# A change to a kernel

A Trainium2 kernel in raw Bass. Each change is traced through the code before it is run; then its result is given, and at the end why.

## The inputs

From the reference program:

~~~python
D_MODEL = 1024
BATCH = 1
SEQ = 1024
DEPTH = 2
DEC_BATCH = 1
DEC_SEQ = 32
PAST_LEN = 256
CHUNK = 64
Q_BLOCK = 128
N_A = (DEPTH + 1) // 2
N_B = DEPTH - N_A
PLE_DIM = 256
EPS = 1e-6
NEG = -1e30
H_A = 16
Q_RANK = 512
KV_RANK = 256
QK_NOPE = 64
QK_ROPE = 32
V_DIM = 64
ROPE_THETA = 10000.0
MLA_SCALE = (QK_NOPE + QK_ROPE) ** -0.5
H_B = 16
KV_H_B = 4
HD_B = 64
G_B = H_B // KV_H_B
FOX_SCALE = HD_B ** -0.5
FORGET_BIAS = 3.0
D_FF = ((8 * D_MODEL + 3 * 256 - 1) // (3 * 256)) * 256
kernel_name = "yoco_mla_fox_streaming_step"
_drawn_inputs = setup_inputs
def setup_inputs(seed: int = 0) -> dict:
    key = jax.random.key(seed)
    ks = iter(jax.random.split(key, 48))
    def nrm(shape, scale=1.0):
        return scale * jax.random.normal(next(ks), shape, jnp.float32)
    def gain(shape):
        return 1.0 + 0.05 * nrm(shape)
    d = D_MODEL
    return {
        "x_prompt": nrm((BATCH, SEQ, d)),
        "x_sample": nrm((DEC_BATCH, DEC_SEQ, d)),
        "p_prompt": nrm((DEPTH, BATCH, SEQ, PLE_DIM)),
        "p_sample": nrm((DEPTH, DEC_BATCH, DEC_SEQ, PLE_DIM)),
        "cache_ckv": nrm((N_A, DEC_BATCH, PAST_LEN, KV_RANK)),
        "cache_kr": nrm((N_A, DEC_BATCH, PAST_LEN, QK_ROPE)),
        "cache_k": nrm((DEC_BATCH, PAST_LEN, KV_H_B, HD_B)),
        "cache_v": nrm((DEC_BATCH, PAST_LEN, KV_H_B, HD_B)),
        "cache_logf": jax.nn.log_sigmoid(FORGET_BIAS + nrm((DEC_BATCH, PAST_LEN, H_B))),
        "w_dq": nrm((N_A, d, Q_RANK), d ** -0.5),
        "g_q": gain((N_A, Q_RANK)),
        "w_uq": nrm((N_A, Q_RANK, H_A * (QK_NOPE + QK_ROPE)), Q_RANK ** -0.5),
        "w_dkv": nrm((N_A, d, KV_RANK + QK_ROPE), d ** -0.5),
        "g_kv": gain((N_A, KV_RANK)),
        "w_uk": nrm((N_A, KV_RANK, H_A, QK_NOPE), KV_RANK ** -0.5),
        "w_uv": nrm((N_A, KV_RANK, H_A, V_DIM), KV_RANK ** -0.5),
        "w_oa": nrm((N_A, H_A * V_DIM, d), (H_A * V_DIM) ** -0.5),
        "g_shared": gain((d,)),
        "w_kb": nrm((d, KV_H_B * HD_B), d ** -0.5),
        "w_vb": nrm((d, KV_H_B * HD_B), d ** -0.5),
        "w_f": nrm((d, H_B), d ** -0.5),
        "b_f": FORGET_BIAS + 0.5 * nrm((H_B,)),
        "w_qb": nrm((N_B, d, H_B * HD_B), d ** -0.5),
        "w_ob": nrm((N_B, H_B * HD_B, d), (H_B * HD_B) ** -0.5),
        "g_mix_pre": gain((DEPTH, d)),
        "g_mix_post": gain((DEPTH, d)),
        "g_ffn_pre": gain((DEPTH, d)),
        "g_ffn_post": gain((DEPTH, d)),
        "w_gate": nrm((DEPTH, d, D_FF), d ** -0.5),
        "w_up": nrm((DEPTH, d, D_FF), d ** -0.5),
        "w_down": nrm((DEPTH, D_FF, d), D_FF ** -0.5),
        "w_ple": nrm((DEPTH, PLE_DIM, d), PLE_DIM ** -0.5),
        "g_ple_gate": gain((DEPTH, d)),
        "w_ple_gate": nrm((DEPTH, d, d), d ** -0.5),
        "g_ple_post": gain((DEPTH, d)),
    }
def setup_inputs(seed=0):
    import zlib
    import numpy as np
    out = dict(_drawn_inputs(seed))
    spreads = {}
    factors = {'g_ple_gate': 4.271}
    for name, (base, spread) in spreads.items():
        noise = np.random.default_rng([zlib.crc32(name.encode()), seed]).standard_normal(out[name].shape)
        drawn = base * np.exp(spread * noise) if base else spread * noise
        out[name] = __import__('jax').numpy.asarray(drawn.astype(out[name].dtype))
    for name, factor in factors.items():
        out[name] = (out[name] * factor).astype(out[name].dtype)
    return out
~~~

## The kernel

This version passes the check below. Parts that the changes do not touch are left out, as marked.

~~~python
from contextlib import ExitStack
import concourse.bass as bass
from concourse import mybir
F32 = mybir.dt.float32
F32R = mybir.dt.float32r
ACT = mybir.ActivationFunctionType
ALU = mybir.AluOpType
AX = mybir.AxisListType
P = 128
D = 1024
KD = D // P
SEQ, DEC, PAST = 1024, 32, 256
T = SEQ + DEC
TK = T + PAST
NB = 3
TB = T // NB
KB = 4
TKB = TK // KB
KT = (TK + P - 1) // P
H = 16
Q_RANK, KV_RANK, NOPE, ROPE, VD = 512, 256, 64, 32, 64
KVH, HD = 4, 64
# ... lines 23 to 28 left out
UW = 1024
# ... lines 30 to 43 left out
    at = SLOTS.get(name) or SLOTS.get(name[:2])
    return at[u] if at else u % 2
def unit_places():
    first, used, gained, uses = {}, {}, {}, {}
    at, use, gain = 0, [0, 0, 0], [0, 0, 0]
    for name, n, g in LIN:
        first[name], used[name], gained[name] = at, list(use), list(gain)
# ... lines 51 to 63 left out
for _n, _c in GROUPS:
# ... lines 65 to 67 left out
SB, NS = TB // 4, 4
# ... lines 69 to 96 left out
for _s in ("s2", "s3", "s4", "s5", "s6", "s7"):
    SQUARES += [((_s, "post", b), m) for m, b in PLACES] if _s in LIN_OUT else in_turn(_s, "post")
    if _s in ALTERNATE:
# ... lines 100 to 102 left out
SQ_AT = {x: n + 1 for n, x in enumerate(SQUARES)}
# ... lines 104 to 113 left out
        ADD_AT[_x] = (_e, 1 + sum(v[0] == _e for v in ADD_AT.values()))
        RINGS[ring_of(_x[0])].append(_x)
RING_AT = {x: n for r in RINGS.values() for n, x in enumerate(r)}
ORDER = [7, 6, 0, 1, 5, 4, 2, 8, 3]
STEPS = len(ORDER)
PAIR = 2 * STEPS
# ... lines 120 to 131 stand in the diff
OUT_PARTS = sorted([(4, 5, 6, 7), (8,), (0, 1, 2, 3)], key=lambda _t: max(ORDER.index(_i) for _i in _t))
OUT_AFTER = {max(_t, key=ORDER.index): _p for _p, _t in enumerate(OUT_PARTS)}
PART_OF = {_i: _p for _p, _t in enumerate(OUT_PARTS) for _i in _t}
def score_banks(s):
    i = ORDER[s % STEPS]
    return range(S_BANK[i], S_BANK[i] + (KEYS[i] + 511) // 512)
def banks_before(s):
    return next(t for t in range(s - 1, s - STEPS - 1, -1) if set(score_banks(t)) & set(score_banks(s)))
def part_needed(tile, hp):
    if tile != min(OUT_PARTS[PART_OF[tile]], key=ORDER.index):
        return None
# ... lines 143 to 154 stand in the diff
    return p % TURN_SLOTS if p < whole else p - 2 * HC + TURN_SLOTS
def slot_before(c):
    return next(b for b in range(c - 1, c - 2 * HC - 1, -1) if turn_slot(b) == turn_slot(c))
D_AT = [16 + (9 * d) // 2 for d in range(24)]
D_AT1 = [40 + 4 * d for d in range(24)]
D_AT2 = [8 + (7 * d) // 2 for d in range(24)]
# ... lines 161 to 166 left out
def group_at(name, u, b):
    if name in ("dkv", "kr"):
# ... lines 169 to 181 left out
def build_program(nc, io):
    with ExitStack() as ctx:
        base = (nc.sbuf_base + 31) // 32 * 32
        end = nc.sbuf_usable_end
        def at(name, shape, dt, offset):
            n = 4
            for x in shape[1:]:
                n *= x
            n = (n + 31) // 32 * 32
            assert base + offset + n <= end, (name, base + offset + n - end)
            return nc.alloc_sbuf_tensor_at(name, shape, dt, offset=base + offset), offset + n
        res, o = at("residual", [P, KD, T], F32, 0)
        n_off = o
        nh, o = at("act_hi", [P, KD, T], F32R, o)
        nl, o = at("act_lo", [P, KD, T], F32R, o)
        up_h, up_l = n_off + 4 * T * 4, n_off + KD * T * 4 + 4 * T * 4
        stgh, _ = at("stage_hi", [P, 2, TK], F32R, up_h)
        stgl, _ = at("stage_lo", [P, 2, TK], F32R, up_l)
        stvh, _ = at("stage_v_hi", [P, 2, 2, TK // 2], F32R, up_h)
        stvl, _ = at("stage_v_lo", [P, 2, 2, TK // 2], F32R, up_l)
# ... lines 202 to 241 left out
        sp, o = at("post_sums", [P, NB, TB], F32, ffn_end)
# ... lines 243 to 258 left out
        assert o <= ffn_end + rows4 + 8 * TB
        mraw, _ = at("mask_raw", [P, 2 * P], F32, yo + rows4)
        cc, _ = at("cached_latent", [P, 2, PAST], F32, yo + 2 * rows4)
        krf, o = at("rope_key", [P, TK], F32, yo + 6 * rows4)
        krt, o = at("rope_table_k", [P, T], F32, yo + 7 * rows4)
        fz, o = at("forget_z", [H, T], F32, yo + 2 * rows4)
        fe, o = at("forget_e", [H, T], F32, o)
        fu, o = at("forget_u", [H, T], F32, o)
        fl, o = at("forget_l", [H, T], F32, o)
        flog, o = at("forget_log", [H, TK], F32, o)
        assert o <= scr
        fcl, o = at("forget_cum_lo", [H, TK], F32R, yo + 2 * rows4)
# ... lines 271 to 281 stand in the diff
        pr, o = at("probs", [P, sum(KEYS)], F32, o)
# ... lines 283 to 288 stand in the diff
        ptl, o = at("probs_t_lo", [P, TURN_SLOTS, 4, P], F32R, attn_off + 4 * 4 * UW)
        assert o <= yo
        ps = ctx.enter_context(nc.psum_tensor("ps", [P, 8, 512], F32))
        def sem(name):
            return ctx.enter_context(nc.semaphore(name))
        const_in = sem("const_in")
# ... lines 295 to 329 left out
        g_sc, g_sig = sem("gate_scaled"), sem("gate_sigmoid")
        fx_a, fx_v = sem("forget_act"), sem("forget_dve")
        at_qk = [sem("at_qk0"), sem("at_qk1")]
        at_v = [sem("at_v0"), sem("at_v1")]
        bias_one = sem("bias_rows_one")
        cache_out = sem("cache_out")
# ... lines 336 to 341 stand in the diff
        def v_slot(g):
            return (g + 2) % 4
        def v_stage(buf, g, rows):
            return buf[0:rows, v_slot(g) // 2, v_slot(g) % 2, 0:512]
        def v_uses(slot, g):
            return sum(v_slot(x) == slot for x in range(g))
# ... lines 348 to 361 left out
        def root_cols(k):
            return ps[0:SB, 6, NS * (k % 2):NS * (k % 2) + NS]
        def spread_to(kind):
            return ps[:, 6, 64:64 + TB] if kind == "pre" else ps[:, 7, 0:TB]
# ... lines 366 to 368 left out
        def bank(g):
            return (g - GROUP0["pg0"] if g >= GROUP0["pg0"] else g) % LBANKS
        halves_of = {n: (io[n + "_hi"], io[n + "_lo"]) for n in ("kA", "vA", "qA", "kB", "vB", "qB", "kr", "nck")}
        def qk_ready(layer, uses):
            return 16 * (uses * QK_DMAS[layer] + KR_DMAS + layer * (H // 2) * QK_DMAS[0])
# ... lines 374 to 399 stand in the diff
            def load_unit(name, slot, use, unit):
                if not (isinstance(use, int) and use == 0):
                    sp.wait_ge(w_rdy[slot], use)
                sp.dma_start(wraw[:, slot, :], io["units"][unit]).then_inc(w_raw[slot], 16)
            def lin_load(name, j):
                slot, use, _ = USES[name, j]
                load_unit(name, slot, use, UNIT0[name] + j)
            sp.dma_start(gains[:], io["gains"]).then_inc(const_in, 16)
            sp.dma_start(ident[:], io["ident"]).then_inc(const_in, 16)
            for b in range(NB):
                sp.dma_start(res[:, :, cols_of(b)], io["xT"][:, :, cols_of(b)]).then_inc(x_in[b], 16)
                if b == 0:
                    for j in range(2):
                        lin_load("dkv", j)
                    lin_load("kr", 0)
            sp.dma_start(mraw[:], io["masks"]).then_inc(mask_in, 16)
            sp.dma_start(krt[0:2 * ROPE, :], io["krt"]).then_inc(tab_in, 16)
            sp.dma_start(cc[:], io["cckvT"]).then_inc(cache_in, 16)
            sp.dma_start(krf[64:64 + ROPE, T:TK], io["ckrT"]).then_inc(ckr_in, 16)
# ... lines 419 to 421 left out
            sp.dma_start(io["kr_out"], krf[64:64 + ROPE, 0:T]).then_inc(kr_out, 16)
            for j in range(2):
                lin_load("uk", j)
            sp.wait_ge(n_t, T_AT[NORM_AT["s1", "kv", 2] + 1])
            sp.dma_start(io["ckv_out"], y[:, 4:6, :]).then_inc(ckv_out, 16)
# ... lines 427 to 429 left out
            sp.dma_start(cs[:], io["cs"]).then_inc(tab_in, 16)
            def store(slot, dsts, waits):
                for s, v in waits:
                    sp.wait_ge(s, v)
                for dst, src in dsts:
                    sp.dma_start(dst, src.bitcast(F32)).then_inc(st_out[slot], 16)
            def both(name, at, slot, rows, cols):
                hi, lo = halves_of[name]
# ... lines 438 to 442 left out
            for dst, src in zip(halves_of["kr"], (krh, krl)):
                sp.dma_start(dst, src[64:64 + ROPE, :].bitcast(F32)).then_inc(kr_sc, 16)
            lin_load("uq", 0)
            lin_load("uq", 1)
            for g in range(2 * KT):
                half, kt = g // KT, g % KT
                rows = min(P, TK - kt * P)
                sp.wait_ge(lin_ev, GROUP0["uv"] + g + 1)
                for t, buf in zip(halves_of["vA"], (stvh, stvl)):
                    sp.dma_start(t[kt * P:kt * P + rows, half * 512:(half + 1) * 512],
                                 v_stage(buf, g, rows).bitcast(F32)).then_inc(sv_out[v_slot(g)], 16)
# ... lines 454 to 458 left out
            def key_rope(b):
                for tiles, src in zip((kh, kl), halves_of["kr"]):
                    for r in range(2):
                        rows = slice(NOPE + r * ROPE, NOPE + (r + 1) * ROPE)
                        sp.dma_start(tiles[b][rows, :].bitcast(F32), src).then_inc(at_qk[b], 16)
            def qk_load(layer, b, h, kv):
                if layer == 0:
                    parts = [(qh[b][:], halves_of["qA"][0][h]), (ql[b][:], halves_of["qA"][1][h]),
                             (kh[b][0:NOPE, :], io["kA_hi_h"][h]), (kl[b][0:NOPE, :], io["kA_lo_h"][h])]
                else:
                    q_hi, q_lo, k_hi, k_lo = io["qB_hi_h"][h], io["qB_lo_h"][h], io["kB_hi_h"][kv], io["kB_lo_h"][kv]
                    parts = [(qh[b][0:HD, :], q_hi), (qh[b][HD:P, :], q_lo), (ql[b][0:HD, :], q_hi),
                             (kh[b][0:HD, :], k_hi), (kh[b][HD:P, :], k_hi), (kl[b][0:HD, :], k_lo),
                             (kl[b][HD:HD + 1, :], io["nck_hi_h"][h]), (kl[b][HD + 1:HD + 2, :], io["nck_lo_h"][h])]
                assert len(parts) == QK_DMAS[layer]
                for dst, src in parts:
# ... lines 475 to 483 stand in the diff
                    qk_load(layer, b, i * 2 + b, kv)
                    sp.wait_ge(at_pv, i * (2 * HC) + (layer * H * HC + (b - 1) * HC))
                    v_load(layer, b, kv if layer else i * 2 + b)
                if layer:
                    qk_load(1, 1, 1, 0)
# ... lines 489 to 493 left out
                else:
                    for b in range(2):
                        again(1, b, 0)
                    with sp.Fori(1, KVH) as kv:
                        for half in range(2):
                            for b in range(2):
                                again(kv * 2 + half, b, kv)
# ... lines 501 to 508 left out
            for s in range(4):
                sp.wait_ge(sv_out[s], 32 * v_uses(s, 2 * KT))
# ... lines 511 to 523 left out
            def tail_loads(layer):
                name = ("oa", "ob")[layer]
                sp.wait_ge(at_pv, (layer + 1) * H * HC)
                sp.dma_start(praw[:], io["pT"][layer]).then_inc(p_in, 16)
# ... lines 528 to 531 left out
                for h, tile in enumerate((ph, praw)):
                    sp.wait_ge((p_hi, p_lo)[h], layer + 1)
                    for b in range(NB):
                        src = tile[:, :, cols_of(b)]
                        sp.dma_start(io["p_parts"][layer, b, :, h], src.bitcast(F32) if h == 0 else src).then_inc(p_st, 16)
                if layer == 0:
                    sp.wait_ge(w_rdy[2], USED["cache"][2] + 1)
                    for tiles, part in ((wh, "hi"), (wl, "lo")):
                        for m in range(2):
                            sp.dma_start(io[f"kB_{part}"][m * P:(m + 1) * P, T:TK],
                                         tiles[:, 2, m * PAST:(m + 1) * PAST].bitcast(F32)).then_inc(cache_out, 16)
                            sp.dma_start(io[f"vB_{part}"][T + m * P:T + (m + 1) * P, :],
                                         tiles[:, 2, (m + 2) * PAST:(m + 3) * PAST].bitcast(F32)).then_inc(cache_out, 16)
# ... lines 545 to 617 left out
        def _(pool):
# ... lines 619 to 773 left out
        def _(pe):
            def three(out, ah, al, bh, bl, first, last):
                nc.tensor.matmul(out, ah, bh, start=first, stop=False)
                nc.tensor.matmul(out, ah, bl, start=False, stop=False)
                return nc.tensor.matmul(out, al, bh, start=False, stop=last)
# ... lines 779 to 783 left out
            def cols(key):
# ... lines 785 to 790 left out
                for s in range(NS):
                    mm = nc.tensor.matmul(root_cols(k)[:, s:s + 1], sum_tile(key)[:, s * SB:(s + 1) * SB], ones[:, 0:1],
                                          start=True, stop=True)
                mm.then_inc(n_col, 1)
            def spread(key):
# ... lines 796 to 803 left out
                mm = nc.tensor.matmul(spread_to(kind), ones[0:SB, :], diag[0:SB].rearrange("p s t -> p (s t)"),
                                      start=True, stop=True)
                mm.then_inc(n_bc, 1)
            def group(g, slot, xh, xl, c, w=TB, K=KD, m=0, M=P, key=None, among=()):
                bank_free(g)
                out = ps[0:M, bank(g), 0:w]
                for k in range(K):
# ... lines 811 to 816 left out
                    mm = three(out, ah, al, xh[:, k, c:c + w], xl[:, k, c:c + w], k == 0, k == K - 1)
                mm.then_inc(lin_rd, 1)
            def place(name, u, b, M=P, key=None, among=()):
                slot, use, _ = USES[name, u]
# ... lines 821 to 842 left out
            for u in range(2):
                slot, use, _ = USES["uk", u]
# ... lines 845 to 851 left out
            for half in range(2):
                pe.wait_ge(w_rdy[half], USED["uv"][half] + 1)
                for kt in range(KT):
# ... lines 855 to 857 left out
                    for k in range(2):
                        c = slice(kt * P, kt * P + rows)
                        bh, bl = wcols(half, k * 512, 512)
                        mm = three(ps[0:rows, bank(g), :], cvh[:, k, c], cvl[:, k, c], bh, bl, k == 0, k == 1)
                    mm.then_inc(lin_rd, 1)
            pe.wait_ge(n_done, HI_AT[NORM_AT["s1", "q", 2] + 1])
            with pe.Fori(0, 4) as i:
                for s in range(2):
                    pe.wait_ge(w_rdy[s], i + (USED["uq"][s] + 1))
                    for m in range(2):
                        for b in range(NB):
                            n = GROUP0["uq"] + (s * 2 + m) * NB + b
                            pe.wait_ge(lin_ev, i * 12 + (n - (LBANKS - 1)))
                            for k in range(4):
                                ah, al = wcols(s, (m * 4 + k) * P, P)
                                mm = three(ps[:, bank(n), 0:TB], ah, al, nh[:, k, cols_of(b)], nl[:, k, cols_of(b)],
                                           k == 0, k == 3)
                            mm.then_inc(lin_rd, 1)
            def attn_pe(layer):
                base_n = layer * H * STEPS
                pe.wait_ge(lin_ev, GROUP0[("oa", "ob")[layer]])
                def scores(pair_no, s, first):
                    hp, i = s // STEPS, ORDER[s % STEPS]
                    if s % STEPS == 0:
                        pe.wait_ge(at_qk[hp], pair_no * (16 * QK_DMAS[layer]) + qk_ready(layer, 1))
                        if first and layer:
                            pe.wait_ge(bias_one, 1)
                    if not (first and banks_before(s) < 0):
                        pe.wait_ge(at_e, pair_no * PAIR + (base_n + banks_before(s) + 1))
                    qc = slice(i * P, i * P + (P if i < 8 else DEC))
                    M = P if i < 8 else DEC
                    k0, k1 = (0, (i + 1) * P) if i < 8 else (SEQ, TK)
                    buf = S_BANK[i]
# ... lines 891 to 893 left out
                    while c < k1:
                        w = min(512, k1 - c)
                        out = ps[0:M, buf + nb, 0:w]
                        dg = masked and (c + w == k1 if i < 8 else c == k0)
                        if layer == 0:
                            mm = three(out, qh[hp][:, qc], ql[hp][:, qc], kh[hp][:, c:c + w], kl[hp][:, c:c + w],
                                       True, not dg)
                        else:
                            nc.tensor.matmul(out, qh[hp][:, qc], kh[hp][:, c:c + w], start=True, stop=False)
                            mm = nc.tensor.matmul(out, ql[hp][0:HD + 2, qc], kl[hp][0:HD + 2, c:c + w], start=False,
                                                  stop=not dg)
                        if dg:
                            dc = w - P if i < 8 else 0
                            mm = nc.tensor.matmul(ps[0:M, buf + nb, dc:dc + M], ident_r[0:M, 0:M],
                                                  mask_r[0:M, layer, 0:M], start=False, stop=True)
                        c += w
                        nb += 1
# ... lines 911 to 963 stand in the diff
                            turn(i, c, first)
                            if (c >= PV_LAG or not first) and not sample:
                                pv(i, c - PV_LAG, first)
                    if drain:
                        for c in range(-PV_LAG, 0):
# ... lines 969 to 974 left out
            def ple_group(layer, b, m):
                n = 24 * layer + b * KD + m
                slot, use, _ = USES[f"pe{layer}", m // 4]
# ... lines 978 to 984 left out
                for k in range(2):
                    ah, al = wcols(slot, ((m % 4) * 2 + k) * P, P)
                    mm = three(ps[:, 3 + n % 3, 0:TB], ah, al, pb[:, b, 0, k, :], pb[:, b, 1, k, :], k == 0, k == 1)
                mm.then_inc(pe_rd, 1)
            def ffn_pe(layer):
# ... lines 990 to 995 left out
                def down(f, par, d, last=False):
# ... lines 997 to 1005 left out
                    mm = three(ps[:, d % 2 if last else 6 + d % 2, 0:TB], wh[:, 2, m * P:(m + 1) * P],
                               wl[:, 2, m * P:(m + 1) * P], hh[par][:, b * TB:(b + 1) * TB], hl[par][:, b * TB:(b + 1) * TB],
                               True, True)
                    mm.then_inc(fd_rd, 1)
                def products(f, slot, b, n0, among=lambda n: None, key=None, first=False):
                    rd, freed = ((fg_rd, f_sg), (fu_rd, f_u))[slot]
                    if not (first and layer == 0):
                        pe.wait_ge(freed, f * 3 + (3 * f0 + b - 2))
                    for k in range(KD):
                        if key is not None:
                            pe.wait_ge(*lo_ready(key, k))
                        xh, xl = nh[:, k, b * TB:(b + 1) * TB], nl[:, k, b * TB:(b + 1) * TB]
                        ah, al = wcols(slot, k * P, P)
                        for pas, (a, x) in enumerate(((ah, xh), (ah, xl), (al, xh))):
                            mm = nc.tensor.matmul(ps[:, 3 * slot + b, 0:TB], a, x, start=(k == 0 and pas == 0),
                                                  stop=(k == KD - 1 and pas == 2))
                            if k == KD - 1 and pas == 2:
                                mm.then_inc(rd, 1)
                            among(n0 + 3 * k + pas + 1)
# ... lines 1025 to 1061 left out
                def last_tile():
                    f, par = NF - 1, (NF - 1) % 2
                    def among(n):
                        if n in D_AT2:
                            down(f - 1, 1 - par, D_AT2.index(n))
                        if n in E_AT2:
                            down(f, par, E_AT2.index(n), True)
                    for n, (slot, b) in enumerate(LAST_ORDER):
                        pe.wait_ge(w_rdy[slot], f + (u[slot] + 1))
                        products(f, slot, b, 24 * n, among)
                    key = f"s{3 + 3 * layer}"
                    for d in range(KD, 3 * KD):
                        down(f, par, d, True)
                        if d == KD + 4:
                            cols((key, "post", 0))
                        elif d == 2 * KD - 1:
                            spread((key, "post", 0))
                        elif d == 2 * KD + 6:
                            cols((key, "post", 1))
                        if d in (2 * KD + 2, 2 * KD + 4, 2 * KD + 6):
                            ple(0, (d - 2 * KD - 2) // 2)
                    spread((key, "post", 1))
# ... lines 1084 to 1159 left out
            with pe.Fori(0, 4) as i:
                for s in range(2):
                    pe.wait_ge(w_rdy[s], i + (USED["qb"][s] + 1))
                    for b in range(NB):
                        n = GROUP0["qb"] + s * NB + b
                        pe.wait_ge(lin_ev, i * 6 + (n - (LBANKS - 1)))
                        for k in range(KD):
                            ah, al = wcols(s, k * P, P)
                            mm = three(ps[:, bank(n), 0:TB], ah, al, nh[:, k, cols_of(b)], nl[:, k, cols_of(b)],
# ... lines 1169 to 1175 left out
        def _(act):
# ... lines 1177 to 1259 left out
            def hi_of(n, rd, out, src, **kw):
                act.wait_ge(*rd)
                nc.scalar.activation(out, src, ACT.Copy, **kw).then_inc(sp_hi, 1)
# ... lines 1263 to 1291 left out
            for s in range(2):
                act.wait_ge(sv_out[s], 32 * v_uses(s, 2 * KT))
            with act.Fori(0, 4) as i:
                for h in range(4):
                    if h == 1:
                        for s in range(2, 4):
                            act.wait_ge(sv_out[s], 32 * v_uses(s, 2 * KT))
# ... lines 1299 to 1303 left out
            def attn_act(layer):
                base_n, base_c = layer * H * STEPS, layer * H * HC
                def stored():
                    for n in range(2):
                        act.wait_ge(st_out[n], 32 * (4 + 8) + layer * (48 * (1 + 5 - n) + 32 * 4))
                def exps(i, s, first):
                    tile = ORDER[s % STEPS]
                    if first and layer and tile == 0 and s < STEPS:
                        stored()
                    M = P if tile < 8 else DEC
# ... lines 1314 to 1320 stand in the diff
                    act.wait_ge(at_t, i * (2 * HC) + (base_c + c + 1))
                    if not (first and slot_before(c) < 0):
                        act.wait_ge(at_pv, i * (2 * HC) + (base_c + slot_before(c) + 1))
                    for dst, src in turned(c, pth):
                        last = nc.scalar.activation(dst, src, ACT.Copy)
                    last.then_inc(at_hi, 1)
                def outs(i, c):
                    if is_out(c):
                        dst, src, _ = out_part(c, i, nh)
                        act.wait_ge(at_pv, i * (2 * HC) + (base_c + c + 1))
                        nc.scalar.activation(dst, src, ACT.Copy).then_inc(at_ohi, 1)
                def pair(i, first, drain=False):
                    for s in range(T_LAG if drain else PAIR):
# ... lines 1334 to 1346 stand in the diff
                pair(0, True)
                with act.Fori(1, H // 2) as i:
                    pair(i, False)
                pair(H // 2, False, True)
            attn_act(0)
            def split_high(slot, use, free):
# ... lines 1353 to 1355 left out
            def ffn_act(layer):
                f0 = layer * NF
                s, sf = f"s{2 + 3 * layer}", f"s{3 + 3 * layer}"
                def silu(f, b, first=False):
# ... lines 1360 to 1362 left out
                    nc.scalar.activation(sg[:, b, :], ps[:, b, 0:TB], ACT.Silu).then_inc(f_sg, 1)
# ... lines 1364 to 1623 left out
        def _(dve):
            V = nc.vector
# ... lines 1626 to 1650 left out
            def low(key, j0=0, j1=None):
                s, kind, b = key
                c = cols_of(b)
                for j in range(j0, TILES[kind] if j1 is None else j1):
                    dve.wait_ge(n_hi, HI_AT[NORM_AT[key]] + j + 1)
                    hi, lo, raw = {"kv": (cvh, cvl, y[:, 4 + j, c] if kind == "kv" else None),
# ... lines 1657 to 1670 left out
            kv, q = [[("s1", kind, b) for b in range(NB)] for kind in ("kv", "q")]
# ... lines 1672 to 1736 left out
            for m in range(8):
                for b in range(KB):
# ... lines 1739 to 1757 left out
                    elif n == 14:
                        dve.wait_ge(kr_hi, 1)
                        V.tensor_tensor(krl[64:64 + ROPE, :], krf[64:64 + ROPE, :], krh[64:64 + ROPE, :].bitcast(F32),
                                        ALU.subtract).then_inc(kr_lo, 1)
# ... lines 1762 to 1773 left out
            def q_lo(i, n, done):
                h, c = n // NB, slice(n % NB * TB, (n % NB + 1) * TB)
                dve.wait_ge(sp_hi, i * 12 + done + n + 1)
                V.tensor_tensor(stgl[:, h % 2, c], qf[:, n % 2, :], stgh[:, h % 2, c].bitcast(F32),
                                ALU.subtract).then_inc(q_done, 1)
# ... lines 1779 to 1788 left out
            def attention(layer):
                base_n, base_c = layer * H * STEPS, layer * H * HC
                def neg_max(i, s):
                    k, tile = s % STEPS, ORDER[s % STEPS]
                    M = P if tile < 8 else DEC
                    dve.wait_ge(at_s, i * PAIR + (base_n + s + 1))
                    V.tensor_reduce(nmx[0:M, k:k + 1], score_tile(tile), AX.X, ALU.max, negate=True).then_inc(at_nm, 1)
                def invert(i, s, first):
                    k, tile = s % STEPS, ORDER[s % STEPS]
                    M = P if tile < 8 else DEC
                    dve.wait_ge(at_e, i * PAIR + (base_n + s + 1))
                    if not (first and s < STEPS):
                        dve.wait_ge(at_p, i * PAIR + (base_n + s - STEPS + 1))
                    V.reciprocal(rinv[0:M, k:k + 1], rsum[0:M, k:k + 1]).then_inc(at_r, 1)
                def lo(i, c):
                    dve.wait_ge(at_hi, i * (2 * HC) + (base_c + c + 1))
                    for (dst, src), (hi, _) in zip(turned(c, ptl), turned(c, pth)):
                        last = V.tensor_tensor(dst, src, hi.bitcast(F32), ALU.subtract)
                    last.then_inc(at_lo, 1)
                def outs(i, c):
# ... lines 1809 to 1815 stand in the diff
                            neg_max(i, s)
# ... lines 1817 to 1823 stand in the diff
                                outs(i, c - OUT_LAG)
                    if drain:
                        for c in range(-OUT_LAG, 0):
                            outs(i, c)
                pair(0, True)
# ... lines 1829 to 1831 left out
            def ffn(layer):
                f0 = layer * NF
                s, sf = f"s{2 + 3 * layer}", f"s{3 + 3 * layer}"
                def regular(at):
                    return sorted([(p, "down", d) for d, p in enumerate(at)]
                                  + [(24 * (b + 1), "gate", b) for b in range(NB)]
                                  + [(72 + 24 * (b + 1), "mul", b) for b in range(NB)]
                                  + [(108 + 21 * b, "lo", b) for b in range(NB)])
                def down(f, d, first=False, last=False):
                    m, b = d % KD, d // KD
                    c = slice(b * TB, (b + 1) * TB)
                    src = ps[:, d % 2 if last else 6 + d % 2, 0:TB]
                    dve.wait_ge(fd_rd, f * 24 + (24 * f0 + d + 1))
                    if first:
                        V.tensor_copy(y[:, m, c], src).then_inc(f_acc, 1)
                    else:
                        V.tensor_tensor(y[:, m, c], src, y[:, m, c], ALU.add).then_inc(f_acc, 1)
                def gate(f, b):
                    dve.wait_ge(fg_rd, f * 3 + (3 * f0 + b + 1))
                    V.tensor_tensor(ps[:, b, 0:TB], ps[:, b, 0:TB], rsp[:, cols_of(b)], ALU.mult).then_inc(f_g, 1)
# ... lines 1852 to 1858 left out
                def lo(f, par, b):
                    c = cols_of(b)
                    dve.wait_ge(f_hi, f * 3 + (3 * f0 + b + 1))
                    V.tensor_tensor(hl[par][:, c], sg[:, b, :], hh[par][:, c].bitcast(F32), ALU.subtract).then_inc(f_lo, 1)
                def ple_low(j):
                    slot, use, _ = USES[f"pe{layer}", j]
                    dve.wait_ge(w_hi[slot], use + 1)
                    V.tensor_tensor(wl[:, slot, :], wraw[:, slot, :], wh[:, slot, :].bitcast(F32),
                                    ALU.subtract).then_inc(w_rdy[slot], 1)
# ... lines 1868 to 2147 left out
    def cols(m, width=P):
# ... lines 2149 to 2161 left out
    kr = w["w_dkv"][0][:, KV_RANK:]
# ... lines 2163 to 2187 left out
    for name, n, _ in LIN:
# ... lines 2189 to 2202 left out
    cols = {"mix_pre0": eight(w["g_mix_pre"][0], every), "q": eight(w["g_q"][0], [0, 1, 2, 3] * 2),
            "mix_post0": eight(w["g_mix_post"][0], every), "ffn_pre0": eight(w["g_ffn_pre"][0], every),
            "ffn_post0": eight(w["g_ffn_post"][0], every), "ple_gate0": eight(w["g_ple_gate"][0], every),
            "ple_post0": eight(w["g_ple_post"][0], every), "shared": eight(w["g_shared"], every),
            "shared_v": eight(w["g_shared"], [0, 0, 1, 1, 2, 2, 3, 3]),
            "shared_v2": eight(w["g_shared"], [4, 4, 5, 5, 6, 6, 7, 7]),
# ... lines 2209 to 2214 left out
    half = ROPE // 2
# ... lines 2216 to 2246 left out
    io = {n: nc.dram_tensor(n, a.shape, F32, kind="ExternalInput").ap() for n, a in arrays.items()}
    def dram(name, shape, kind="Internal"):
        io[name] = nc.dram_tensor(name, shape, F32, kind=kind).ap()
# ... lines 2250 to 2256 left out
    for part in ("hi", "lo"):
# ... lines 2258 to 2285 left out
~~~

## The check

Each version is built for the chip and then run in the instruction-level simulator with its race detector on. The run must end, and the outputs must be finite and agree with the reference within bounds. A version can fail by a data race, a semaphore race, a deadlock, NaN or inf, wrong values, a read of memory that it has not written, or a refusal by the build. The simulator fills memory that was never written with NaN and refuses most reads of bytes that still belong to an earlier tile.

## Change 1, to the kernel above

~~~diff
--- before.py
+++ after.py
@@ -120,12 +120,19 @@
 T_LAG = 4
 TURN_SLOTS = 4
 PV_LAG, OUT_LAG = 2, 2
+RUNS = [(6, 7), (0, 1), (4, 5), (8,), (2, 3)]
+RUN_STEPS = [5, 5, 6, 6, 7, 8, 9, 10, 11, 12, 12]
+def blocks_of(run):
+    if run == (8,):
+        return [(k, 8) for k in range(3)]
+    a, b = run
+    return [(k, t) for k in range(b) for t in (a, b)] + [(b, b)]
 CHUNKS = []
-for _s in range(PAIR):
-    _i = ORDER[_s % STEPS]
-    _n = 3 if _i == 8 else _i + 1
-    CHUNKS += [(_s, _i, _k, min(4, _n - _k)) for _k in range(0, _n, 4)]
-HC = len(CHUNKS) // 2
+for _run in RUNS:
+    _all = blocks_of(_run)
+    CHUNKS += [(_run, _all[_k:_k + 4], _k == 0, _k + 4 >= len(_all)) for _k in range(0, len(_all), 4)]
+HC = len(CHUNKS)
+assert HC == len(RUN_STEPS)
 KEYS = [(_i + 1) * P for _i in range(8)] + [DEC + PAST]
 S_BANK = {7: 0, 6: 2, 0: 0, 1: 1, 5: 2, 4: 0, 2: 2, 8: 3, 3: 2}
 PROB_AT = {_i: sum(KEYS[:_i]) for _i in range(9)}
@@ -143,12 +150,14 @@
     return (3 * hp + PART_OF[4] + 1 if tile == 8
             else 3 * (hp - 1) + (PART_OF[8] if tile > 3 else PART_OF[0]) + 1)
 def chunk(c):
-    s, i, k0, n = CHUNKS[c % (2 * HC)]
-    last = k0 + n == (3 if i == 8 else i + 1)
-    return s + c // (2 * HC) * PAIR, i, k0, n, last
-def chunks_of(s):
-    at = s // PAIR * 2 * HC
-    return [at + c for c, x in enumerate(CHUNKS) if x[0] == s % PAIR]
+    return CHUNKS[c % HC]
+def step_of(c):
+    return max(ORDER.index(t) for t in chunk(c)[0]) + c // HC * STEPS
+def chunks_at(s):
+    return [h * HC + k for h in (-1, 0, 1) for k, x in enumerate(RUN_STEPS) if h * STEPS + x == s]
+def last_turn(s):
+    tile = ORDER[s % STEPS]
+    return s // STEPS * HC + max(k for k, x in enumerate(CHUNKS) if tile in x[0])
 def turn_slot(c):
     p = c % (2 * HC)
     whole = 2 * HC // TURN_SLOTS * TURN_SLOTS
@@ -271,11 +280,11 @@
         fcum, o = at("forget_cum", [H, TK], F32, o)
         fch, o = at("forget_cum_hi", [H, TK], F32R, o)
         assert o <= yo + 6 * rows4
-        qh, ql, kh, kl, vh, vl = [], [], [], [], [], []
+        qh, ql, kh, kl, vv = [], [], [], [], []
         o = yo
         for b in range(2):
             for tiles, name, shape in ((qh, "q_hi", [P, T]), (ql, "q_lo", [P, T]), (kh, "k_hi", [P, TK]),
-                                       (kl, "k_lo", [P, TK]), (vh, "v_hi", [P, KT, VD]), (vl, "v_lo", [P, KT, VD])):
+                                       (kl, "k_lo", [P, TK]), (vv, "v_both", [P, KT, 2, VD])):
                 tile, o = at(f"{name}{b}", shape, F32R, o)
                 tiles.append(tile)
             assert b or o <= scr
@@ -283,6 +292,7 @@
         nmx, o = at("neg_max", [P, STEPS], F32, o)
         rsum, o = at("row_sum", [P, STEPS], F32, o)
         rinv, o = at("row_inv", [P, STEPS], F32, o)
+        osum, o = at("out_partial", [P, 512], F32, o)
         assert o <= top
         pth, o = at("probs_t_hi", [P, TURN_SLOTS, 4, P], F32R, attn_off + 4 * UW)
         assert o == attn_off + 3 * 4 * UW
@@ -336,6 +346,7 @@
         at_s, at_t, at_pv = sem("at_scores"), sem("at_turned"), sem("at_pv")
         at_nm, at_r, at_p, at_lo, at_olo = (sem("at_negmax"), sem("at_rinv"), sem("at_probs"),
                                             sem("at_pt_lo"), sem("at_o_lo"))
+        at_oadd = sem("at_o_lo_added")
         at_e, at_hi, at_ohi = sem("at_exp"), sem("at_pt_hi"), sem("at_o_hi")
         def cols_of(b):
             return slice(b * TB, (b + 1) * TB)
@@ -374,26 +385,30 @@
         def v_ready(layer, uses):
             return 16 * V_DMAS * (uses + layer * (H // 2))
         def turned(c, buf):
-            _, i, _, n, _ = chunk(c)
+            run, of, _, _ = chunk(c)
+            n = len(of)
             v = ps[:, 4 + c % 2, :].rearrange("p (t q) -> p t q", q=P)
-            if i < 8:
+            if run != (8,):
                 return [(buf[:, turn_slot(c), 0:n, :], v[:, 0:n, :])]
             return [(buf[:, turn_slot(c), 0:2, 0:DEC], v[:, 0:2, 0:DEC]),
                     (buf[0:DEC, turn_slot(c), 2, 0:DEC], v[0:DEC, 2, 0:DEC])]
-        def out_part(c, i, buf):
-            _, tile, _, _, last = chunk(c)
+        def last_tile(c):
+            return max(chunk(c)[0], key=ORDER.index)
+        def out_part(c, i, buf, half=0):
+            tile = last_tile(c)
             hp = c // HC
             rows = slice(64 * (hp % 2), 64 * (hp % 2) + 64)
             pair = i + (-1 if c < 0 else 0)
             part = OUT_AFTER[tile]
-            cols, src = ((slice(SEQ, T), ps[0:VD, 7, 0:DEC]) if tile == 8 else
-                         (slice(512, SEQ), ps[0:VD, 7, :]) if tile > 3 else (slice(0, 512), ps[0:VD, 6, :]))
+            of = slice(half * VD, (half + 1) * VD)
+            cols, src = ((slice(SEQ, T), ps[of, 7, 0:DEC]) if tile == 8 else
+                         (slice(512, SEQ), ps[of, 7, :]) if tile > 3 else (slice(0, 512), ps[of, 6, :]))
             return buf[rows, pair, cols], src, 3 * hp + part + 1
         def score_tile(tile):
             M = P if tile < 8 else DEC
             return ps[0:M, 0:4, :].rearrange("p a b -> p (a b)")[:, 512 * S_BANK[tile]:512 * S_BANK[tile] + KEYS[tile]]
         def is_out(c):
-            return chunk(c)[4] and chunk(c)[1] in OUT_AFTER
+            return chunk(c)[3] and last_tile(c) in OUT_AFTER
         block = ctx.enter_context(nc.Block())
         @block.sync
         def _(sp):
@@ -475,9 +490,9 @@
                     sp.dma_start(dst.bitcast(F32), src).then_inc(at_qk[b], 16)
             def v_load(layer, b, kv):
                 n = "AB"[layer]
-                for tiles, part in ((vh, "hi"), (vl, "lo")):
-                    sp.dma_start(tiles[b][:, 0:KT - 1, :].bitcast(F32), io[f"v{n}_{part}_full"][kv]).then_inc(at_v[b], 16)
-                    sp.dma_start(tiles[b][0:TK % P, KT - 1, :].bitcast(F32), io[f"v{n}_{part}_last"][kv]).then_inc(at_v[b], 16)
+                for x, part in enumerate(("hi", "lo")):
+                    sp.dma_start(vv[b][:, 0:KT - 1, x, :].bitcast(F32), io[f"v{n}_{part}_full"][kv]).then_inc(at_v[b], 16)
+                    sp.dma_start(vv[b][0:TK % P, KT - 1, x, :].bitcast(F32), io[f"v{n}_{part}_last"][kv]).then_inc(at_v[b], 16)
             def attn_loads(layer):
                 def again(i, b, kv):
                     sp.wait_ge(at_s, i * PAIR + (layer * H * STEPS + (b - 1) * STEPS))
@@ -911,53 +926,56 @@
                     mm.then_inc(at_s, 1)
                 base_c = layer * H * HC
                 def turn_waits(i, c, first):
-                    s, _, k0, _, _ = chunk(c)
-                    if k0 == 0:
-                        pe.wait_ge(at_p, i * PAIR + (base_n + s + 1))
+                    if chunk(c)[2]:
+                        pe.wait_ge(at_p, i * PAIR + (base_n + step_of(c) + 1))
                     if not (first and c < 2):
                         pe.wait_ge(at_lo, i * (2 * HC) + (base_c + c - 1))
                 def turn(i, c, first):
-                    s, tile, k0, n, _ = chunk(c)
-                    M = P if tile < 8 else DEC
-                    if tile < 8:
+                    run, of, _, _ = chunk(c)
+                    M = P if run != (8,) else DEC
+                    if run != (8,):
                         turn_waits(i, c, first)
-                    for j in range(n):
-                        kt = k0 + j
+                    for j, (kt, tile) in enumerate(of):
                         kr = P if (tile < 8 or kt < 2) else DEC
                         mm = nc.tensor.transpose(ps[0:kr, 4 + c % 2, j * P:j * P + M],
                                                  pr[0:M, PROB_AT[tile] + kt * P:PROB_AT[tile] + kt * P + kr],
                                                  ident[0:M, 0:M])
                     mm.then_inc(at_t, 1)
                 def pv(i, c, first):
-                    _, tile, k0, n, last = chunk(c)
+                    run, of, begins, ends = chunk(c)
                     hp = c // HC
-                    if k0 == 0:
-                        need = part_needed(tile, hp)
+                    if begins:
+                        need = part_needed(min(run, key=ORDER.index), hp)
                         if need is not None and not (first and need <= 0):
                             pe.wait_ge(at_olo, i * 6 + (3 * layer * H + need))
                     if c % HC == 0 and not (first and c == 0):
                         pe.wait_ge(at_v[hp % 2], (i + (-1 if c < 0 else 0)) * (16 * V_DMAS) + v_ready(layer, 1))
                     pe.wait_ge(at_lo, i * (2 * HC) + (base_c + c + 1))
-                    M = P if tile < 8 else DEC
-                    if tile < 8:
-                        out = ps[0:VD, 6 + tile // 4, (tile % 4) * P:(tile % 4 + 1) * P]
+                    def products(kt, j, n, tile, kr, M):
+                        halves = vv[hp % 2][0:kr, kt if tile < 8 else 8 + kt, :, :].rearrange("p x d -> p (x d)")
+                        q0 = tile % 4 * P if tile < 8 else 0
+                        out = ps[:, 6 + tile // 4 if tile < 8 else 7, q0:q0 + (n - 1) * P + M]
+                        for h, buf in enumerate((pth, ptl)):
+                            p = buf[0:kr, turn_slot(c), j:j + n, 0:M]
+                            mm = nc.tensor.matmul(out, halves, p.rearrange("p t q -> p (t q)") if n > 1 else p[:, 0, :],
+                                                  start=kt == 0 and h == 0, stop=ends and j + n == len(of) and h == 1)
+                        return mm
+                    if run == (8,):
+                        for j, (kt, tile) in enumerate(of):
+                            mm = products(kt, j, 1, tile, P if kt < 2 else DEC, DEC)
                     else:
-                        out = ps[0:VD, 7, 0:DEC]
-                    for j in range(n):
-                        kt = k0 + j
-                        kr = P if (tile < 8 or kt < 2) else DEC
-                        vt = kt if tile < 8 else 8 + kt
-                        mm = three(out, vh[hp % 2][0:kr, vt, :], vl[hp % 2][0:kr, vt, :], pth[0:kr, turn_slot(c), j, 0:M],
-                                   ptl[0:kr, turn_slot(c), j, 0:M], kt == 0, last and j == n - 1)
+                        for j in range(0, len(of), 2):
+                            kt, tile = of[j]
+                            mm = products(kt, j, min(2, len(of) - j), tile, P, P)
                     mm.then_inc(at_pv, 1)
                 def pair(i, first, drain=False):
                     for s in range(T_LAG if drain else PAIR):
                         if not drain:
                             scores(i, s, first)
-                        for c in chunks_of(s - T_LAG):
+                        for c in chunks_at(s):
                             if c < 0 and first:
                                 continue
-                            sample = chunk(c)[1] == 8
+                            sample = chunk(c)[0] == (8,)
                             if sample:
                                 turn_waits(i, c, first)
                                 pv(i, c - PV_LAG, first)
@@ -1314,7 +1332,7 @@
                     k = s % STEPS
                     act.wait_ge(at_nm, i * PAIR + (base_n + s + 1))
                     if not (first and s < STEPS):
-                        act.wait_ge(at_t, i * (2 * HC) + (base_c + chunks_of(s - STEPS)[-1] + 1))
+                        act.wait_ge(at_t, i * (2 * HC) + (base_c + last_turn(s - STEPS) + 1))
                     nc.scalar.activation(pr[0:M, PROB_AT[tile]:PROB_AT[tile] + KEYS[tile]], score_tile(tile), ACT.Exp,
                                          bias=nmx[0:M, k:k + 1], accum_out=rsum[0:M, k:k + 1]).then_inc(at_e, 1)
                 def hi(i, c, first):
@@ -1334,13 +1352,15 @@
                         todo = [] if drain else [s]
                         if first and not layer and s == STEPS - 1:
                             stored()
-                        for c in chunks_of(s - T_LAG):
+                        for c in chunks_at(s):
                             if c >= 0 or not first:
                                 hi(i, c, first)
                             if c >= OUT_LAG or not first:
                                 outs(i, c - OUT_LAG)
                             while todo:
                                 exps(i, todo.pop(), first)
+                        while todo:
+                            exps(i, todo.pop(), first)
                     if drain:
                         for c in range(-OUT_LAG, 0):
                             outs(i, c)
@@ -1809,7 +1829,12 @@
                     if is_out(c):
                         dst, src, n = out_part(c, i, nl)
                         dve.wait_ge(at_ohi, i * 6 + (3 * layer * H + n))
-                        V.tensor_tensor(dst, src, out_part(c, i, nh)[0].bitcast(F32), ALU.subtract).then_inc(at_olo, 1)
+                        hp, src_cols = c // HC, src.shape[-1]
+                        part = osum[64 * (hp % 2):64 * (hp % 2) + VD, 0:src_cols]
+                        _, src_lo, _ = out_part(c, i, nl, 1)
+                        V.tensor_tensor(part, src_lo, out_part(c, i, nh)[0].bitcast(F32), ALU.subtract).then_inc(at_oadd, 1)
+                        dve.wait_ge(at_oadd, i * 6 + (3 * layer * H + n))
+                        V.tensor_tensor(dst, src, part, ALU.add).then_inc(at_olo, 1)
                 def pair(i, first, drain=False):
                     for s in range(T_LAG if drain else PAIR):
                         if not drain:
@@ -1817,7 +1842,7 @@
                         todo = [s - 1] if (s >= 1 or not first) and not (drain and s > 0) else []
                         while todo:
                             invert(i, todo.pop(), first)
-                        for c in chunks_of(s - T_LAG):
+                        for c in chunks_at(s):
                             if c >= 0 or not first:
                                 lo(i, c)
                             if c >= OUT_LAG or not first:
~~~

### Trace

1. Hunks in order.
- Chunk table: `RUNS`, `RUN_STEPS`, `blocks_of`; `HC` changes.
- Helpers: `chunk`, `step_of`, `chunks_at`, `last_turn`.
- SBUF: `vh`/`vl` merge into `vv` `[P, KT, 2, VD]`; new `osum` `[P, 512]`.
- Semaphore `at_oadd`.
- `turned`, `last_tile`, `out_part` (a half index selects PSUM partitions 0:64 or 64:128 of banks 6, 7), `is_out`.
- `v_load` destinations.
- TensorE: `turn_waits`, `turn`, `pv` (banks 4 to 7), the pair loop.
- ScalarE: `exps` wait on `at_t`; the `todo` flush.
- VectorE: `outs` in two instructions; `chunks_at` in its loop.

2. Chunk table. Run (6, 7) has 7*2+1 = 15 blocks, 4 chunks (4, 4, 4, 3). (0, 1) has 3, 1 chunk. (4, 5) has 11, 3 chunks. (8,) has 3, 1 chunk. (2, 3) has 7, 2 chunks. `HC` = 11, and `RUN_STEPS` has 11 entries, so the assert holds. Tile a = b-1 needs keys 0..a, which is `range(b)`; tile b gets (b, b) as well. Coverage is exact.

3. Schedule. Within a pair, `chunks_at` gives c = -5 at s=0, -4 at 1, -3 at 2, -2 and -1 at 3; none at 4; 0, 1 at 5; 2, 3 at 6; 4 at 7; 5, 6, 7 at 8, 9, 10; 8 at 11; 9, 10 at 12; none at 13; 11, 12 at 14; 13, 14 at 15; 15 at 16; 16 at 17. Chunks 17 to 21 are the next trip's -5 to -1. Every chunk occurs once, in order, and the drain's s=0..3 takes the last five. Do the empty steps 4 and 13 lose an exponential? ScalarE's added `while todo: exps(...)` after the loop runs it.

4. Turns before probabilities? `step_of` is 1, 3, 5, 7, 8 for the five runs, while their first turns are at 5, 7, 8, 11, 12. `invert` of step x is issued on VectorE at x+1, ahead of the turn needing it. Waiting for the later tile of each run is enough where `at_p` counts steps in order. The incrementing engine's lines are left out.

5. Reuse of `pr`. `exps` at s=9 (tile 7) waits for `last_turn(0)` = chunk 3, turned at 6. At s=13 (tile 5) it waits for chunk 7, turned at 10. At s=15 (tile 2) it waits for chunk 10, turned at 12. At s=0 of a later trip, `(0-9)//9*11+3` = -8, chunk 14 of the trip before. All turns precede their waits.

6. Turn slots. 2*HC = 22, `whole` = 20, so chunks 20 and 21 take slots 2 and 3. `slot_before(20)` = 18. Can `hi(20)` wait for `pv(18)` in a cycle? TensorE issues `turn(20)`, then `pv(18)`, which needs `at_lo` of 18 only. Chunk 21 needs `pv(19)`, issued after `turn(21)`. Chunk 0 of a later trip has slot 0, last used by -6; chunk 2 has slot 2, last used by -2. No cycle. Banks 4 and 5 alternate by `c % 2`; 22 is even, so parity survives the trip, and `at_lo` of c-2 guards each reuse.

7. PV matmuls. `halves` is `[kr, 128]`, contiguous, hi then lo. For (0,6),(0,7): q0 = 256, width 256, bank 7 columns 256:512. The odd block (7,7) has q0 = 384, width 128. For (4, 5) q0 = 0, for (2, 3) 256 of bank 6. All fit a bank, and M = 128 fills the array. The contraction rows agree at kr. For tile 8, `8 + kt` gives 8, 9, 10, and the last uses 32 rows, as `v_load` fills.

8. Accumulation bits. `start` is set only on the first product of a run. The Trainium skill's PSUM page says such a matmul clears the bits of the whole bank on the quadrants written, while leaving data. Does the start of (4, 5) break (6, 7), in bank 7 too? All pv of (6, 7) precede it in queue order, so finished columns only keep data. In bank 6, (0, 1) finishes before (2, 3) starts. (7,7) meets bits set by the kt=0 pair. Tile a's columns never see a `stop`; the same page says last_mm has no observable effect.

9. Bank guards. `part_needed` is called with the run's first tile: 7, 0, 5, 8, 2. Tiles 5 and 2 give None, since 7 and 0 open their parts. pv(11) needs the prior head's part 1, made by `outs(8)` at c=10; pv(11) is at c=13. pv(8) needs part 0, `outs(7)` at c=9; pv(8) is at c=10. pv(15) needs part 2 from `outs(10)` at c=12. `at_olo` now follows the second VectorE instruction, so both PSUM reads, upper partitions included, end before TensorE returns to that bank. ScalarE reads the bank before `at_ohi` and VectorE after it, so no collision is seen.

10. `outs` arithmetic. Rows 0:64 hold v_hi*(p_hi+p_lo), rows 64:128 v_lo*(p_hi+p_lo). `hi` rounds the first. Then `part` = rows 64:128 - hi and `dst` = rows 0:64 + part, so hi + dst is the full sum. Each instruction has one PSUM and one SBUF tensor input, within the one-PSUM-input rule. `out_part(…, 1)` differs in PSUM rows only.

11. `osum` read after write: VectorE waits `at_oadd` at i*6 + 3*layer*H + n, with one increment per output. First: n=1, value 1. A trip i=1 with hp=-1, part 2 gives 6-3+3 = 6, the sixth. Exact. The Vector page warns that same-engine read-after-write needs such a wait.

12. `osum` reuse: parts of one head share rows 64*(hp%2). Part 0 to part 1 is ordered through `at_olo`, pv(8), `at_pv`, `at_ohi`. Does part 2's subtract overwrite what part 1's add reads? In mid loop, `outs(8)` is at s=12 and `outs(10)` at s=14, after `invert(13)`, which waits for an exponential that followed `neg_max(13)`, later than the add in VectorE order. In the drain, `outs(-3)` and `outs(-1)` come nearly adjacent; this is write-after-read on the strict FIFO that the PSUM page gives VectorE. The earlier instruction streams its reads first, and the next output trails them.

13. Space. `vv` equals `vh` + `vl`: 11*2*64*4 = 5632 bytes. `osum` adds 2048 bytes before `assert o <= top`; `top` is left out, so the total cannot be formed. It is also unseen what else lies on those bytes; `tail_loads` starts `praw` after the last `at_pv`, which could precede the last `osum` use, but its address is left out.

14. Counts. `at_v` still gets four DMAs per load, and pv waits at `c % HC == 0`. `v_load`'s guard i*22 + (b-1)*11 is head completion under the new HC. `last_tile` inside `ffn_pe` is local there and leaves the outer one as it is.

15. Weighing. No printed line yields a cycle, a wrong index or an unordered bank access. The riskiest new access is the `osum` round trip and the upper-half PSUM read; `dve.wait_ge(at_oadd, ...)` and the later `at_olo` increment close them. The remaining doubt is the unseen placement of `osum` and the drain's write-after-read. The forecast is a pass.

Verdict before the run: it passes the check (chance of passing: 77 in 100).

### Result

The version failed with a data race.

~~~text
RaceCondition: Single-core race (core 0)
WRITE(out_partial_121) without proper synchronization with prior op READ(out_partial_121) which is DVE instruction #857, but this WRITE is only synchronized with DVE instructions through #856.
Prior Instruction I-16310 : DVE TensorTensor wait:S[at_o_lo_added]>=47 out=[dt.float32r@act_lo_51_set+549088:[[8448, 64], [1, 32]]] in=[dt.float32@ps_set+3584:[[4096, 64], [1, 32]], dt.float32@out_partial_121_set+32768:[[512, 64], [1, 32]]] op=AluOpType.add  update:S[at_o_lo]++1
Current Instruction I-16312 : DVE TensorTensor wait:S[at_o_hi]>=48 out=[dt.float32@out_partial_121_set+32768:[[512, 64], [1, 512]]] in=[dt.float32@ps_set+265216:[[4096, 64], [1, 512]], dt.float32@act_hi_50_set+548064:[[8448, 64], [1, 512]]] op=AluOpType.subtract  update:S[at_o_lo_added]++1
~~~

## Trying a fix

Step 12 names this write-after-read but trusts queue order. The prior add waits `at_o_lo_added` >= 47 and reads 32 columns of `osum`, tile 8's part; the current subtract waits `at_o_hi` >= 48 and overwrites them. A completion wait on `at_olo` between them is missing, and it belongs in `outs`.

~~~diff
--- before.py
+++ after.py
@@ -1836,4 +1836,5 @@
                         dve.wait_ge(at_oadd, i * 6 + (3 * layer * H + n))
                         V.tensor_tensor(dst, src, part, ALU.add).then_inc(at_olo, 1)
+                        dve.wait_ge(at_olo, i * 6 + (3 * layer * H + n))
                 def pair(i, first, drain=False):
                     for s in range(T_LAG if drain else PAIR):
~~~

Every add now completes before VectorE issues anything later, so the next subtract cannot overtake a read of `osum`, in the drain or between layers. The count matches the `at_oadd` wait, since both semaphores rise once per output, and the wait needs only the add just issued, so it adds no cycle. No space changes. The risk left is a hidden race of another engine on the bytes of `osum` after attention, whose neighbours are not printed. Chance of passing: 84 in 100.

The patched version passed the check.

The run confirms that waiting for `at_olo` after the add clears the race, though not on a chip, and no later fault showed. The patch cures the fault and keeps the whole change. It orders slightly more than needed: everything VectorE issues after an add waits for it, where only the next subtract must. A wait just before that subtract, for the count one lower, would also do.

## Why change 1 failed

The check's rule is that a VectorE write after an earlier VectorE instruction's read needs proof that the read completed, even on one engine. Before the change `outs` was one subtract straight into `nl`, with no scratch to reuse.

A chip is likely unharmed: the subtract's PSUM input starts at partition 64, the add's at 0, so the Trainium skill's VectorE model holds the subtract until the add finishes. By that model the patch's wait changes no result on a chip and only gives the check its proof. Neither version was run on a chip.

The trace in hindsight. Step 12 went wrong after reaching the exact pair. It closed the question with the strict FIFO that the Trainium skill's PSUM page gives VectorE, and so assumed that the race detector accepts issue order on one engine for a write after a read. FIFO order is not a completion signal, and for the drain the step looked for no semaphore.

The printed code showed the gap. The step itself had found that `invert(13)` orders parts 1 and 2 in mid loop. In the drain `todo` is empty for `s > 0`, `neg_max` is skipped, and the `at_olo` wait in `pv` stands only under `begins` and a part that is needed, which run (2, 3) does not have.

Step 11 applied the rule to the read after write and stopped there. Step 15 kept the drain's write-after-read as a doubt, but said that "the later `at_olo` increment" closed the round trip; no printed VectorE line waited for that increment.

To carry over. When a change adds a scratch buffer that one engine writes and reads in turn, look for a semaphore wait covering the last read before each rewrite, and repeat the search in the drain, where the loop's other waits are gone.
